# A change to a kernel

A Trainium2 kernel in raw Bass. Each change is traced through the code before it is run; then its result is given, and at the end why.

## The inputs

From the reference program:

~~~python
D_MODEL = 1024
BATCH = 1
SEQ = 256
DEPTH = 2
GLA_HEADS = 4
GLA_DK = 64
GLA_DV = 128
GLA_RANK = 16
GLA_TAU = 16.0
GLA_CHUNK = 64
DIFF_HEADS = 4
DIFF_DH = 64
DIFF_DV = 2 * DIFF_DH
Q_BLOCK = 128
A_QK = GLA_HEADS * GLA_DK
A_V = GLA_HEADS * GLA_DV
B_QK = DIFF_HEADS * 2 * DIFF_DH
B_V = DIFF_HEADS * DIFF_DV
EVEN_IN = 2 * A_QK + 2 * A_V + GLA_RANK + 2 * B_QK + B_V
EVEN_MIX = A_V + B_V
DIL_PATTERNS = ((128, 1), (512, 4), (2048, 16))
DIL_GROUPS = 3
DIL_HEADS = 4
DIL_DH = 128
ODD_IN = DIL_GROUPS * 3 * DIL_HEADS * DIL_DH
ODD_MIX = DIL_HEADS * DIL_DH
D_FF = 2816
CONV_W = 3
EPS = 1e-6
N_EVEN = (DEPTH + 1) // 2
N_ODD = DEPTH // 2
HEAD_DIM = 64
D_MIX = D_MODEL
DN_HEADS = 6
DN_WIDTH = DN_HEADS * HEAD_DIM
FX_HEADS = 6
FX_WIDTH = FX_HEADS * HEAD_DIM
POOL_GROUPS = 4
POOL_WIDTH = D_MIX - DN_WIDTH - FX_WIDTH
POOL_GROUP_DIM = POOL_WIDTH // POOL_GROUPS
POOL_WINDOWS = (2, 4, 8, 16)
CONV_WIDTH = 4
DN_CHUNK = 64
FX_BLOCK = 128
N_EXPERTS = 8
TOP_K = 2
def setup_inputs(seed=0):
    out = dict(first_inputs(seed))
    for name, value in second_inputs(seed + 1).items():
        if name != "x":
            out[name + "_2"] = value
    return out
def setup_inputs(seed=0):
    import zlib
    import numpy as np
    out = dict(_drawn_inputs(seed))
    spreads = {}
    factors = {'ev_gla_gain': 4.326,
     'ev_dq_gain': 3.449,
     'ev_dk_gain': 3.798,
     'ev_lq1': 3.946,
     'ev_lk1': 8.0,
     'ev_diff_gain': 3.469,
     'od_q_gain': 8.0,
     'od_k_gain': 8.0,
     'ffn_conv_b': 4.644,
     'dn_onorm_2': 4.983,
     'fx_qnorm_2': 7.998,
     'fx_knorm_2': 8.0,
     'ev_lk2': 3.254,
     'pool_scale_2': 4.501,
     'norm2_2': 3.708}
    for name, (base, spread) in spreads.items():
        noise = np.random.default_rng([zlib.crc32(name.encode()), seed]).standard_normal(out[name].shape)
        drawn = base * np.exp(spread * noise) if base else spread * noise
        out[name] = __import__('jax').numpy.asarray(drawn.astype(out[name].dtype))
    for name, factor in factors.items():
        out[name] = (out[name] * factor).astype(out[name].dtype)
    return out
~~~

## The kernel

This version passes the check below. Parts that the changes do not touch are left out, as marked.

~~~python
import numpy as np
P = 128
S = 256
NT = S // P
D = 1024
KC = D // P
TW = 256
RING = 6
RAW = 3
SPLIT = 3
HALF = 1024
EPS = 1e-6
NEG = -1e30
D_FF, D_FFE, N_EXP = 2816, 1536, 8
G_FFN = D_FF // TW
G_EXP = D_FFE // TW
PASSES = 2
CH = 64
# ... lines 19 to 25 left out
M2_SUM_HALVES = {7: (0,), 0: (0, 1), 1: (0, 1), 2: (0, 1), 4: (1,), 5: (0, 1), 6: (0, 1)}
M2_UNITS = (3, 4, 5, 0, 1, 2, 6, 7, 8, 9, 10, 11, 12, 13, 14)
# ... lines 28 to 33 stand in the diff
         ("m1_out", M2_OUT), ("moe", 3 * G_EXP * N_EXP)]
BASE = {}
N_TILES = 0
for _n, _k in SIZES:
    BASE[_n] = N_TILES
# ... lines 39 to 50 left out
CST_W = [("ident", 128), ("eps", 1), ("one", 1), ("half", 1), ("blk64", 128), ("ones", 256), ("reset", 512), ("glamask", 128),
# ... lines 52 to 62 left out
def constants():
# ... lines 64 to 89 left out
    for b in (1, 2, 4, 8, 16, 32):
        lo, hi = (pc, fc) if b == 1 else (fc, pc)
# ... lines 92 to 107 left out
def build(nc, w_dram, x_dram, prm_dram, cst_dram, out_dram, stop=None):
# ... lines 109 to 114 left out
    AX = mybir.AxisListType
    ADD, SUB, MUL, MAX, MIN = ALU.add, ALU.subtract, ALU.mult, ALU.max, ALU.min
    X = nc.alloc_sbuf_tensor("X", [P, NT, D], F32)
    HN = nc.alloc_sbuf_tensor("HN", [P, NT, D], F32)
# ... lines 119 to 194 left out
    eps, one, half1 = cst("eps"), cst("one"), cst("half")
    sems = {}
    def sem(name):
        if name not in sems:
            sems[name] = nc.alloc_semaphore(name)
        return sems[name]
# ... lines 201 to 204 left out
    s_in = [sem(f"x_in{t}") for t in range(NT)]
    s_const, s_prm, s_late, s_out = sem("const_in"), sem("params_in"), sem("late_const_in"), sem("out_done")
# ... lines 207 to 209 left out
    def plan(key, bank, tile=None):
        if tile is None:
            n_full[bank] += 1
            uses[key] = (bank, n_use[bank], full[bank], n_full[bank])
        else:
            uses[key] = (bank, n_use[bank], w_used, tile + 1)
        n_use[bank] += 1
# ... lines 217 to 219 left out
        def __call__(self, key, tile=None):
# ... lines 221 to 224 left out
    def await_full(eng, key):
        eng.wait_ge(uses[key][2], uses[key][3])
    def release(ins, key):
        ins.then_inc(free[uses[key][0]], 1)
    def await_free_of(eng, key):
        eng.wait_ge(free[uses[key][0]], uses[key][1] + 1)
    def claim(pe, key):
        b, k = uses[key][:2]
        if k:
            pe.wait_ge(free[b], k)
# ... lines 235 to 243 left out
    def plan_attn_step(i, name, heads, groups, combine, rot, parts="st"):
# ... lines 245 to 257 left out
    def plan_even():
        tiles, rot = Rot([0, 1, 2, 3]), Rot([4, 5, 6, 7])
        for J, name in enumerate(EV_SEQ):
            tiles(("ev", name), BASE["ev_in"] + J)
        scores = lambda h: [("evd", "s", 2 * h, 0), ("evd", "s", 2 * h + 1, 0)]
        for key in [("ev", "la"), ("ev", "kwT"), ("ev", "att", 0), ("ev", "att", 1), ("ev", "ss", 0), ("ev", "ss", 1), *scores(0), *scores(1),
                    ("ev", "kv", 0), ("ev", "kv", 1), ("ev", "kv", 2), ("evd", "t", 0, 0), ("ev", "ss", 2), ("ev", "o", 0),
                    ("evd", "t", 1, 0), ("ev", "o", 1), ("ev", "ss", 3), *scores(2), *scores(3), ("ev", "oT", 0), ("ev", "oT", 1),
                    ("evd", "o", 0), ("evd", "o", 1), ("evd", "t", 2, 0), ("evd", "t", 3, 0)]:
            rot(key)
        plan(("ev", "oT", 2), 7)
        plan(("ev", "oT", 3), 4)
        plan_y("ev", BASE["ev_out"] + EV_OUT - 1)
# ... lines 271 to 297 stand in the diff
    def plan_m2(m):
        t0 = BASE[f"{m}_in"]
        tiles, rot = Rot([0, 1, 2, 3]), Rot([4, 5, 6, 7])
        for J, jj in enumerate(M2_SEQ):
            tiles((m, "in", jj), t0 + J)
# ... lines 303 to 308 left out
        def step_yx(s):
            for r in range(2):
                rot((m, "Y", s, r))
                if s < GD_STEPS:
                    rot((m, "X", s, r))
# ... lines 314 to 368 left out
    MOE_TILES = 3 * MOE_GROUPS
# ... lines 370 to 445 left out
    od = NS()
    a = Carve()
    od.QK = a(24 * 256).rearrange("p (g j c t) -> p g j c t", g=3, j=4, c=2)
    od.V = [v3(a(1024), 2), v3(a(1024), 2)]
    a(ff_n + 2 * gh_n - a.at)
    od.SQ = v3(a(1024), 2)
    od.QN = v3(a(1024), 2)
    od.SM = a(2 * 1152).rearrange("p (u g k) -> p u g k", u=2, g=3)
    od.EX = a(2 * 1152).rearrange("p (u g k) -> p u g k", u=2, g=3)
    a(WL1_AT - a.at)
    od.PT = a(2 * 1152).rearrange("p (u g k) -> p u g k", u=2, g=3)
# ... lines 457 to 481 left out
    m2.S = a(768).rearrange("p (b c v) -> p b c v", b=2, c=3)
# ... lines 483 to 514 left out
    st_ss, st_rs = Stats.get(4), Stats.get(2)
# ... lines 516 to 537 left out
    def bank4(key, n=4):
        return bank(key)[:, 0:n * P].rearrange("p (a b) -> p a b", a=n)
    y_names = {"even": "ev", "odd": "od"}
    resid_of = {}
# ... lines 542 to 570 left out
    half_used = sem("half_used")
# ... lines 572 to 578 left out
    hi_done, lo_done = sem("hi_done"), sem("lo_done")
# ... lines 580 to 601 left out
    def moe_tile(gs, part):
        if part == "down":
            return 3 * gs + 4 if gs < MOE_GROUPS - 1 else MOE_TILES - 1
        return (0 if part == "up0" else 1) if gs == 0 else 3 * gs - (1 if part == "up0" else 0)
# ... lines 606 to 610 left out
    def _(sp):
        x_tiles = x_dram.rearrange("b (t p) d -> p (b t) d", p=P)
        for t in range(NT):
            sp.dma_start(X[:, t, :], x_tiles[:, t, :]).then_inc(s_in[t], 16)
        sp.dma_start(CS[:, 0:N_FIRST], cst_dram[:, 0:N_FIRST]).then_inc(s_const, 16)
        sp.dma_start(PR[:, 0:N_NORM], prm_dram[:, 0:N_NORM]).then_inc(s_const, 16)
        def load(t, slot):
            src = w_dram[t] if isinstance(t, int) else w_dram[bass.ds(t, 1), :, :].rearrange("a p n -> (a p) n")
# ... lines 619 to 625 stand in the diff
        rounds = (n_split - RAW) // RAW
        with sp.Fori(0, rounds) as i:
# ... lines 628 to 633 left out
        def load_experts(p):
            t0 = MOE0 + p * MOE_TILES
            for t in range(t0, t0 + RING if not p else t0):
# ... lines 637 to 642 left out
            with sp.Fori(0, (MOE_TILES - first) // RING) as i:
                for u in range(RING):
                    sp.wait_ge(sem("moe_lo"), RING * i + (p * MOE_TILES + first + u - RING + 1))
                    load(RING * i + (MOE0 + first + u), raw_slot(t0 + first + u))
# ... lines 647 to 654 left out
        for b in (0, 2, 1, 3):
            await_free_of(sp, ("y", last_resid, b))
            t, cols = b // 2, slice((b % 2) * 512, (b % 2 + 1) * 512)
            sp.dma_start(out_tiles[:, t, cols], X[:, t, cols]).then_inc(s_out, 16)
        sp.wait_ge(s_out, 64)
    @block.gpsimd
    def _(pool):
# ... lines 662 to 668 left out
        def mixer2(m):
# ... lines 670 to 691 left out
            pool.tensor_tensor(m2.DEC, m2.DEC, over_heads(negc, 6), ADD).then_inc(sem(m + "_gd"), 1)
# ... lines 693 to 701 left out
    def _(pe):
# ... lines 703 to 709 left out
        def await_half(name, h):
            pe.wait_ge(lo_done, 2 * BASE[name + "_in"] + h + 1)
        def last_norm():
            def turned(t):
                for h in range(2):
                    key = ("norm", 7, 2 * t + h)
                    await_free_of(pe, ("y", resid_of[7], 2 * t + h))
                    claim(pe, key)
                    for k in range(4):
                        ins = pe.transpose(bank(key)[:, k * P:(k + 1) * P], X[:, t, (4 * h + k) * P:(4 * h + k + 1) * P], ident)
                    done(ins, key)
# ... lines 721 to 756 left out
        def in_channel_half(name, j, key, hf, units=2):
# ... lines 758 to 796 left out
        def in_channel(name, j, key, units=2):
# ... lines 798 to 802 left out
        def done(ins, key):
            ins.then_inc(uses[key][2], 1)
        def sums(key, sq, sqname, n, mat, o=0, w=512):
# ... lines 806 to 808 left out
        def attn_step(i, name, heads, groups, combine, scores, src, values, dv, parts="stv"):
# ... lines 810 to 872 left out
        def even():
# ... lines 874 to 940 left out
            def scores(h):
                for j in (h // 2 * 2, h // 2 * 2 + 1):
                    await_free_of(pe, ("ev", f"bqk{j}"))
                for c in range(2):
                    claim(pe, ("evd", "s", 2 * h + c, 0))
                for n, (o, w) in enumerate(((0, P), (P, 256))):
                    for c in range(2):
                        key = ("evd", "s", 2 * h + c, 0)
                        q, k = [ev.QK[half[c], h // 2 * 2 + x, h % 2, :] for x in range(2)]
                        ins = mm(bank(key)[:, o:o + w], q[:, n * P:(n + 1) * P], k[:, 0:w], start=True, stop=True)
                        if n:
                            done(ins, key)
# ... lines 953 to 959 left out
            def values(h):
                await_free_of(pe, ("evd", "t", h, 0))
                await_free_of(pe, ("ev", f"bv{h // 2}"))
                for n in range(NT):
                    key = ("evd", "o", n)
                    if h == 0:
                        claim(pe, key)
                    for kt in range(n + 1):
                        b = n + kt
                        ins = mm(bank(key)[:, h * P:(h + 1) * P], ev.PT[:, h % 2, 0, b * P:(b + 1) * P], ev.BV[:, kt, h * P:(h + 1) * P],
                                 start=(kt == 0), stop=(kt == n))
                    if h == 3:
                        done(ins, key)
# ... lines 973 to 995 left out
            values(2)
            values(3)
# ... lines 998 to 1009 left out
        def odd():
            pe.wait_ge(s_late, 16 * LATE)
            def pair_half(n, q):
                in_pair_half("od", 2 * n, [("od", "in", n, t) for t in range(NT)], q)
            def normed_turned(n):
# ... lines 1015 to 1027 stand in the diff
                    claim(pe, key)
                    q, k, bk = od.QK[:, g, h // 2, h % 2, :], od.QK[:, g, 2 + h // 2, h % 2, :], bank(key)
                    mm(bk[:, 0:P], q[:, 0:P], k[:, 0:P], start=True, stop=True)
                    done(mm(bk[:, P:P + 256], q[:, P:256], k[:, 0:256], start=True, stop=True), key)
            def turned(h):
                pe.wait_ge(sem("od_w"), 2 * h + 2)
                for g in range(3):
                    key = ("od", "t", h, g)
                    claim(pe, key)
# ... lines 1037 to 1053 stand in the diff
            def last_heads():
                h = 2 * (BASE["od_out"] - BASE["od_in"]) + 2
                for tt in range(NT):
                    order = [(k, hf) for k in range(2) for hf in range(2)] if tt == 0 else [(k, hf) for hf in range(2) for k in range(2)]
                    for k, hf in order:
# ... lines 1059 to 1063 left out
                                       slice(tt * P, (tt + 1) * P), False, k == 1)
                        if k and b < 3:
# ... lines 1066 to 1094 stand in the diff
            half = [slice(0, 64), slice(64, 128)]
            G_, GL_, BT_, C_ = m2.ROW[0:6, 0, :], m2.ROW[0:6, 1, :], m2.ROW[0:6, 2, :], m2.ROW2[0:6, 2, :]
# ... lines 1097 to 1106 left out
            def within_chunks(name, src):
# ... lines 1108 to 1110 left out
                for t in range(NT):
                    for g in range(3):
                        for k in range(2):
                            for r in range(2):
                                c = k ^ r
                                cols = slice(t * P + c * CH, t * P + (c + 1) * CH)
# ... lines 1117 to 1128 left out
            def step_m(s):
                for r in range(2):
# ... lines 1131 to 1134 left out
                    await_free_of(pe, (m, "X", s - 1, r) if s > 1 else (m, "M", 0, r))
# ... lines 1136 to 1146 left out
            def turned(name, src, c0):
                for t in range(NT):
                    key = (m, name, t)
                    claim(pe, key)
                    for c in range(3):
                        ins = pe.transpose(bank(key)[:, c * P:(c + 1) * P], src[:, c0 + c, t * P:(t + 1) * P], ident)
                    done(ins, key)
# ... lines 1154 to 1245 left out
            def state_out(n):
                key, t = (m, "vp", n), n // 2
                cols = slice(n * CH, (n + 1) * CH)
# ... lines 1249 to 1254 left out
            def state_read(n):
                key = (m, "o", n // 2)
                cols = slice(n * CH, (n + 1) * CH)
# ... lines 1258 to 1359 left out
        def moe(p):
# ... lines 1361 to 1402 left out
            def up(gs, i):
# ... lines 1404 to 1407 left out
                for half in range(2):
# ... lines 1409 to 1411 left out
                    for k in range(KC // 2):
                        kk = half * (KC // 2) + k
                        cols = slice(k * 512, (k + 1) * 512)
# ... lines 1415 to 1481 left out
        def ffn(name, groups, kind):
# ... lines 1483 to 1488 left out
            def up(gs, i, first=False):
                for half in range(2):
# ... lines 1491 to 1493 left out
                    for c in range(2):
                        b = 4 + 2 * half + c
                        pe.wait_ge(free[b], k0[b] + gs + body * i)
                        for kk in range(KC):
                            if first and half == 0 and c == 0:
                                await_chunk({"ffn0": 1, "ffn1": 3, "ffn2": 5}[name], kk)
# ... lines 1500 to 1543 left out
        pe.wait_ge(s_const, 32)
# ... lines 1545 to 1562 left out
    def _(act):
        A = act.activation
        chain = [0]
        s_act = sem("act_chain")
        def link(ins):
            chain[0] += 1
            ins.then_inc(s_act, 1)
            act.wait_ge(s_act, chain[0])
        def mark(ins):
            chain[0] += 1
            ins.then_inc(s_act, 1)
        def logs():
            act.preload_act_table_set("natural_log_exp_and_others")
        def last_norm():
            def square(t, h):
                await_free_of(act, ("y", resid_of[7], 2 * t + h))
                cols, part = slice(h * 512, (h + 1) * 512), st_ss[:, 2 * t + h:2 * t + h + 1]
                return A(HN[:, t, cols], X[:, t, cols], ACT.Square, scale=D ** -0.5, accum_out=part)
            def root(t, ins):
                part, rs = st_ss[:, 2 * t:2 * t + 2], st_rs[:, t:t + 1]
                link(ins)
                link(A(rs, part[:, 1:2], ACT.Ln, bias=part[:, 0:1]))
                ins = A(rs, rs, ACT.Exp, scale=-0.5)
                ins.then_inc(sem("rstd"), 1)
            def plus_eps(t, ins):
                part = st_ss[:, 2 * t:2 * t + 1]
                link(ins)
                mark(A(part, part, ACT.Identity, bias=eps))
# ... lines 1591 to 1602 left out
            act.wait_ge(sem("rstd"), NT * 8)
            for h in range(2):
# ... lines 1605 to 1610 stand in the diff
                return
# ... lines 1612 to 1625 stand in the diff
                        link(ins)
                        mark(A(part, part, ACT.Identity, bias=eps))
                link(ins)
                rs = st_rs[:, t:t + 1]
                link(A(rs, part, ACT.Ln, bias=st_ss[:, 2 * t:2 * t + 1]))
                A(rs, rs, ACT.Exp, scale=-0.5).then_inc(sem("rstd"), 1)
# ... lines 1632 to 1634 left out
            if n < 7:
                for c in range(KC):
                    b, k = norm_place(c)
                    if k == 0:
# ... lines 1639 to 1645 stand in the diff
                if n == 0:
                    feed(n)(SPLIT - 1)
                if n in ffn_of_norm:
                    act.preload_act_table(ACT.Silu)
                    for k in range(EARLY, SPLIT):
                        hi(ffn_of_norm[n], k, 0)
                return
        def normed_hi(t):
            act.wait_ge(sem("hn"), 2 * (7 * NT + t) + 2)
            A(HNH[:, t, :], HN[:, t, :], ACT.Copy).then_inc(sem("hn_hi"), 1)
        def hi(name, j, i):
            t = BASE[name] + j
            await_raw(act, t, 2 * i)
            if j >= SPLIT:
                act.wait_ge(w_used, t - SPLIT + 1 + 2 * RAW * i)
            else:
# ... lines 1662 to 1668 stand in the diff
                    await_full(act, ("od", "o", 3))
            A(WH[:, j % SPLIT, :], tile_ap(t), ACT.Copy).then_inc(hi_done, 2)
        def ffn_ahead(mixer):
            n = norm_after[mixer]
            for k in range(EARLY if n in ffn_of_norm else 0):
                hi(ffn_of_norm[n], k, 0)
        def hi_half(name, h):
            t0 = BASE[name + "_in"]
            await_raw(act, t0 + h // 2)
            if h >= SPLIT:
                u = h - SPLIT
                if u % 2:
                    act.wait_ge(w_used, t0 + u // 2 + 1)
# ... lines 1682 to 1686 left out
        def squares(src, sq, name):
            A(sq, src, ACT.Square).then_inc(sem(name), 1)
        def rsqrt(key, rs, name, scale, o=0, w=512):
# ... lines 1690 to 1692 left out
            A(rs[:, o:o + w], rs[:, o:o + w], ACT.Exp, scale=-0.5).then_inc(sem(name), 1)
        def attn_step(i, name, heads, groups, combine, SM, EX, PT, parts="et"):
            if i < heads and "e" in parts:
                for c in range(combine):
# ... lines 1697 to 1705 left out
                    for n, sl in enumerate((slice(0, P), slice(P, 384))):
                        j = 2 * u + n
                        ins = A(EX[:, b, :, sl], SM[:, u % 2, :, sl], ACT.Exp, bias=st_mx[:, j:j + 1],
                                accum_out=st_sum[:, j:j + 1])
# ... lines 1710 to 1718 left out
        def out_norm(name, t, heads, width, sq, sname):
            key = (name, "o", t)
            await_full(act, key)
            for h in range(heads):
                ins = A(sq[:, t, h * width:(h + 1) * width], bank(key)[:, h * width:(h + 1) * width], ACT.Square,
                        accum_out=st_o[:, t * 8 + h:t * 8 + h + 1])
# ... lines 1725 to 1727 left out
            A(st_or[:, o], st_or[:, o], ACT.Exp, scale=-0.5).then_inc(sem(sname), 1)
# ... lines 1729 to 1742 left out
        def even():
# ... lines 1744 to 1758 left out
            def exps(h):
                for c in range(2):
                    u = 2 * h + c
                    act.wait_ge(sem("evd_mx"), u + 1)
                    if h >= 2 and c == 0:
                        act.wait_ge(sem("evd_w"), h - 1)
                    for n, sl in enumerate((slice(0, P), slice(P, 384))):
                        j = 2 * u + n
                        ins = A(ev.EX[:, u % 4, 0, sl], ev.SM[:, u % 2, 0, sl], ACT.Exp, bias=st_mx[:, j:j + 1], accum_out=st_sum[:, j:j + 1])
                    ins.then_inc(sem("evd_e"), 1)
            def turned(h):
                key = ("evd", "t", h, 0)
                await_full(act, key)
                release(A(ev.PT[:, h % 2, 0, :], bank(key)[:, 0:384], ACT.Copy), key)
# ... lines 1773 to 1794 left out
            A(ev.T1, ev.T1, ACT.Ln, bias=one).then_inc(sem("ev_a"), 1)
# ... lines 1796 to 1798 left out
            A(ev.ENB, ev.B, ACT.Exp, scale=-1.0 / 16).then_inc(sem("ev_a"), 1)
            act.wait_ge(sem("ev_b"), 2)
            A(ev.EW, ev.EW, ACT.Exp, scale=1.0 / 16).then_inc(sem("ev_a"), 1)
# ... lines 1802 to 1842 left out
            exps(2)
# ... lines 1844 to 1846 left out
            exps(3)
            next_tile(12)
            copy_half(ev.BV, ("ev", "bv1"), 1)
            turned(2)
            fd(29)
            turned(3)
# ... lines 1853 to 1858 left out
            ffn_ahead("ev")
        def odd():
# ... lines 1861 to 1867 stand in the diff
                for t in range(NT):
                    key = ("od", "in", n, t)
                    await_full(act, key)
# ... lines 1871 to 1881 stand in the diff
                    await_full(act, key)
                    dst = od.QK[:, g, 2 * k:2 * k + 2, :, t * P:(t + 1) * P].rearrange("p j c t -> p (j c) t")
                    release(A(dst, bank4(key), ACT.Copy, scale=gain), key)
            def exps(h):
                attn_step(h, "od", 4, 3, 1, od.SM, od.EX, od.PT, "e")
            def turned(h):
                attn_step(h + 1, "od", 4, 3, 1, od.SM, od.EX, od.PT, "t")
# ... lines 1889 to 1921 stand in the diff
        def mixer2(m, l):
            fd = feed(4 + 2 * l)
# ... lines 1924 to 1932 left out
            link(A(RA, abf[0:6, :], ACT.Abs, bias=prm(f"dtb{l}")[0:6, :]))
            link(A(RA, RA, ACT.Exp, scale=-1.0))
            A(RA, RA, ACT.Ln, bias=one[0:6, :]).then_inc(ra, 1)
            A(BT, abf[32:38, :], ACT.Copy).then_inc(ra, 1)
            link(A(RC, abf[64:70, :], ACT.Copy))
            link(A(RF, RC, ACT.Abs, bias=prm(f"fb{l}")[0:6, :]))
            link(A(RF, RF, ACT.Exp, scale=-1.0))
            A(RF, RF, ACT.Ln, bias=one[0:6, :]).then_inc(ra, 1)
# ... lines 1941 to 1955 left out
            def beta():
# ... lines 1957 to 1959 left out
                A(BT, BT, ACT.Identity, scale=0.5, bias=half1[0:6, :]).then_inc(ra, 1)
# ... lines 1961 to 1982 left out
            def decays():
                act.wait_ge(sem(m + "_gd"), 2)
                A(m2.DEC, m2.DEC, ACT.Exp).then_inc(sem(m + "_dec"), 1)
                act.wait_ge(sem(m + "_egb_in"), 32)
                A(m2.EGB, m2.EGB, ACT.Exp).then_inc(sem(m + "_egb"), 1)
# ... lines 1988 to 2004 left out
            def out_square(t):
                key = (m, "o", t)
                await_full(act, key)
                A(m2.OSQ[:, t, :], bank(key)[:, 0:384], ACT.Square).then_inc(sem(m + "_osq"), 1)
            def out_root(t):
# ... lines 2010 to 2012 left out
                A(st_or[:, o], st_or[:, o], ACT.Exp, scale=-0.5).then_inc(sem(m + "_ors"), 1)
# ... lines 2014 to 2101 left out
        def router():
            act.wait_ge(sem("r_mx"), 1)
            for t in range(NT):
                ins = A(mo.EX[:, t * 8:t * 8 + 8], mo.LG[:, t * 8:t * 8 + 8], ACT.Exp, bias=st_mx[:, t:t + 1],
                        accum_out=st_sum[:, t:t + 1])
            ins.then_inc(sem("r_e"), 1)
        def moe(p):
# ... lines 2109 to 2115 left out
            def hi(tile, i):
                await_raw(act, w0 + tile, 3 * BODY // RING * i)
                if tile >= SPLIT:
                    act.wait_ge(w_used, w0 + tile - SPLIT + 1 + 3 * BODY * i)
                elif tile == 0:
                    act.wait_ge(w_used, w0)
                elif tile == 1:
                    await_full(act, ("router", "logits"))
                else:
                    await_full(act, ("moe", p, "gsl"))
                A(EWH[tile % SPLIT][:, :], tile_ap(w0 + tile), ACT.Copy).then_inc(sem("moe_hi"), 1)
# ... lines 2127 to 2133 left out
            for hf in range(2):
                for c in range(KC):
                    key = ("moe", p, "gx", hf, c)
                    if c % 2 == 0:
                        await_full(act, key)
                        release(A(mo.XG[:, c, 4 * hf:4 * hf + 4, :].rearrange("p e s -> p (e s)"), bank(key)[:, :], ACT.Copy,
                                  scale=g[:, 7 * KC + c:7 * KC + c + 1]), key)
# ... lines 2141 to 2179 left out
            for hf in range(2):
# ... lines 2181 to 2184 left out
                A(YH[:, hf * 512:(hf + 1) * 512], PS[4 + hf][:, :], ACT.Copy, scale=mo.GSL[:, N_EXP - 1:N_EXP]).then_inc(sem("moe_yh_last"), 1)
# ... lines 2186 to 2270 left out
    def _(dve):
        TT, TS, STT = dve.tensor_tensor, dve.tensor_scalar, dve.scalar_tensor_tensor
        chain = [0]
        s_dve = sem("dve_chain")
        def mark(ins):
            chain[0] += 1
            ins.then_inc(s_dve, 1)
            return chain[0]
        def after(n):
            dve.wait_ge(s_dve, n)
        def link(ins):
            after(mark(ins))
        def prep():
            dve.wait_ge(s_prm, 32)
            link(TT(st_lamp, prm("lq"), prm("lk"), MUL))
            dve.tensor_reduce(st_lam, v3(st_lamp, 2), AX.X, ADD).then_inc(sem("prep"), 1)
# ... lines 2287 to 2297 left out
        def last_norm():
# ... lines 2299 to 2302 left out
            def added(b):
                key = ("y", resid_of[7], b)
                await_full(dve, key)
                xs = X[:, b // 2, (b % 2) * 512:(b % 2 + 1) * 512]
                release(TT(xs, xs, PS[b][:, :], ADD), key)
            for b in range(3):
                added(b)
            dve.wait_ge(sem("rstd"), NT * 7 + 1)
            for b in range(2):
                await_free_of(dve, ("y", resid_of[7], b))
            for h in range(2):
                cols = slice(h * 512, (h + 1) * 512)
                TS(HN[:, 0, cols], X[:, 0, cols], st_rs[:, 0:1], None, MUL).then_inc(sem("hn"), 1)
# ... lines 2316 to 2318 left out
            normed_lo(0, 0)
        def norm(n):
# ... lines 2321 to 2326 stand in the diff
                    cols = slice(h * 512, (h + 1) * 512)
                    TS(HN[:, t, cols], X[:, t, cols], st_rs[:, t:t + 1], None, MUL).then_inc(sem("hn"), 1)
            g = prm("norm")
            if n == 0:
                dve.wait_ge(s_const, 32)
# ... lines 2332 to 2350 left out
        def normed_lo(p, t):
            dve.wait_ge(sem("hn_hi"), NT * p + t + 1)
            TT(HNL[t][:, :], HN[:, t, :], HNH[:, t, :].bitcast(F32), SUB).then_inc(sem("hn_lo"), 1)
# ... lines 2354 to 2357 left out
        def lo_half(name, h):
            dve.wait_ge(hi_done, 2 * BASE[name + "_in"] + h + 1)
# ... lines 2360 to 2379 left out
        def attn_step(i, name, heads, groups, combine, SM, EX, WC, masks, row=None):
# ... lines 2381 to 2441 left out
        def even():
# ... lines 2443 to 2462 left out
            def softmax(h):
                for c in range(2):
                    u = 2 * h + c
                    key = ("evd", "s", u, 0)
                    if u >= 2:
                        dve.wait_ge(sem("evd_e"), u - 1)
                    await_full(dve, key)
                    release(TT(ev.SM[:, u % 2, 0, :], bank(key)[:, 0:384], cst("cmask"), ADD), key)
                    await_free_of(dve, key)
                    for n, sl in enumerate((slice(0, P), slice(P, 384))):
                        j = 2 * u + n
                        ins = dve.tensor_reduce(st_mx[:, j:j + 1], ev.SM[:, u % 2, 0, sl], AX.X, MAX, negate=True)
                    ins.then_inc(sem("evd_mx"), 1)
# ... lines 2476 to 2507 left out
            dve.tensor_tensor_scan(ev.B, cst("reset"), ev.MN, 0.0, MUL, ADD).then_inc(sem("ev_b"), 1)
# ... lines 2509 to 2553 left out
            softmax(2)
# ... lines 2555 to 2557 left out
            softmax(3)
# ... lines 2559 to 2569 left out
        def odd():
            fd = feed(2)
            fd(5)
# ... lines 2573 to 2586 stand in the diff
                    await_free_of(dve, key)
                    dve.sem_inc(sem("od_qn"), 1)
            def softmax(h):
                attn_step(h, "od", 4, 3, 1, od.SM, od.EX, None, lambda g: dm[:, g, :])
            def divided(h):
                dve.wait_ge(sem("od_e"), h + 1)
                link(dve.reciprocal(st_ri[:, 2 * h:2 * h + 2], st_sum[:, 2 * h:2 * h + 2]))
                for n, sl in enumerate((slice(0, P), slice(P, 384))):
                    ex = od.EX[:, h % 2, :, sl]
# ... lines 2596 to 2619 stand in the diff
            lo("ffn1", 0, 0)
            for h in (2, 3):
                out_lo_of(h)
            resid("od")
        def mixer2(m, l):
# ... lines 2625 to 2630 left out
            link(TS(R1, R1, prm(f"dtb{l}")[0:6, :], 0.0, ADD, MAX))
            link(TT(R1, R1, R0, ADD))
            link(TS(R1, R1, st_nea[0:6, l:l + 1], None, MUL))
            link(dve.tensor_tensor_scan(G_, cst("reset")[0:6, 0:256], R1, 0.0, MUL, ADD))
# ... lines 2635 to 2638 left out
            link(TS(R1, R2, prm(f"fb{l}")[0:6, :], 0.0, ADD, MIN))
# ... lines 2640 to 2643 left out
            def normed(k):
                j = M2_SUM_ORDER[k]
                dve.wait_ge(sem(m + "_rs"), k + 1)
                key = (m, "in", j)
                for c in M2_SUM_HALVES[j]:
                    u = 2 * j + c
                    rs = m2.RS[:, k % 2, c * 256:(c + 1) * 256]
                    if j < 3:
                        ins = STT(m2.QKN[:, u, :], m2.Y[:, u, :], 1.0 if u < 3 else 0.125, rs, MUL, MUL)
                    else:
                        gain = st_gain[:, 2 + l:3 + l] if u < 12 else prm(f"fxk{l}")
                        ins = STT(m2.FQK[:, u - 9, :], bank(key)[:, c * 256:(c + 1) * 256], gain, rs, MUL, MUL)
                n = mark(ins)
                after(n)
                dve.sem_inc(sem(m + "_nu"), 1)
                if j >= 3:
                    dve.sem_inc(free[uses[key][0]], 1)
# ... lines 2661 to 2685 left out
            def update(s):
                for r in range(2):
                    key = (m, "Y", s, r)
                    await_full(dve, (m, "X", s, r) if s < GD_STEPS else key)
# ... lines 2690 to 2764 left out
            def out_sums(t):
                dve.wait_ge(sem(m + "_osq"), t + 1)
                dve.tensor_reduce(st_o[:, t * 8:t * 8 + 6], h3(m2.OSQ[:, t, :]), AX.X, ADD).then_inc(sem(m + "_oss"), 1)
# ... lines 2768 to 2861 left out
        def router():
# ... lines 2863 to 2866 left out
            dve.wait_ge(sem("rstd"), NT * 8)
            release(TT(t2(LG), t2(bank(key)[:, 0:16]), bc(st_rs[:, 0:2], 2, 8), MUL), key)
            await_free_of(dve, key)
            dve.tensor_reduce(st_mx[:, 0:2], t2(LG), AX.X, MAX, negate=True).then_inc(sem("r_mx"), 1)
# ... lines 2871 to 2911 left out
        def moe(p):
# ... lines 2913 to 2947 left out
            def expert_out(e, i):
                dve.wait_ge(sem("moe_yh"), (N_EXP - 1) * p + e + 1 + 2 * i)
                gate = mo.GSL[:, e:e + 1] if isinstance(i, int) else mo.GSL[:, bass.ds(2 * i + e, 1)]
                for hf in range(2):
                    cols = slice(hf * 512, (hf + 1) * 512)
                    STT(YL[hf][:, :], PS[4 + hf][:, :], gate, YH[:, cols].bitcast(F32), MUL, SUB).then_inc(free[4 + hf], 1)
# ... lines 2954 to 2986 left out
        def ffn(name, groups, kind):
# ... lines 2988 to 2994 left out
            def joined(half, gs, i):
                for c in range(2):
                    b = 4 + 2 * half + c
                    dve.wait_ge(sem(name + "_low"), 4 * gs + 2 * half + c + 1 + 4 * body * i)
                    TT(ff.U[:, gs % 2, half, c, :], ff.U[:, gs % 2, half, c, :], PS[b][:, 0:256], ADD).then_inc(free[b], 1)
# ... lines 3000 to 3070 left out
def pack_params(v):
# ... lines 3072 to 3076 left out
    def cols(a, n):
# ... lines 3078 to 3110 left out
def pack_weights(v):
    w = np.zeros((N_TILES, P, KC * TW), np.float32)
    def put_in(t, mat, cols, at=0):
        a = mat[:, cols]
        w[t].reshape(P, KC, TW)[:, :, at:at + a.shape[1]] = a.reshape(KC, P, a.shape[1]).transpose(1, 0, 2)
    def put_pair(t, mat, cols):
        a = mat[:, cols].reshape(2, KC // 2, P, 2 * TW)
        for j in range(2):
            w[t + j] = a[j].transpose(1, 0, 2).reshape(P, KC * TW)
    def put_out(t, mat, chunks):
        for k, c in enumerate(chunks):
            w[t].reshape(P, 2, D)[:, k] = mat[c * P:(c + 1) * P]
    def span(o, n=TW):
        return slice(o, o + n)
    m, b = v["ev_w_in"][0], BASE["ev_in"]
    put_in(b, m, span(1536, 16))
    for j, o in enumerate([0, 256, 1024, 1280, 1552, 2064, 512, 768, 1808, 2320, 2576, 2832]):
        put_in(b + 1 + j, m, span(o))
# ... lines 3129 to 3135 stand in the diff
        m, b = v["w_in_2"][l], BASE[f"m{l}_in"]
        units = [span(o, P) for o in list(range(0, 1152, P)) + list(range(1548, 2316, P))]
# ... lines 3138 to 3140 left out
        for k, o in enumerate((1536, 1542, 2700)):
            put_in(at[7], m, span(o, 6), P + 32 * k)
# ... lines 3143 to 3145 left out
        put_in(at[8], m, span(1152))
        put_in(at[9], m, span(1408, P))
        put_in(at[9], m, span(2316, P), P)
        put_in(at[10], m, span(2444))
        put_in(at[11], m, span(2706))
        for j in range(M2_OUT):
            put_out(BASE[f"m{l}_out"] + j, v["w_out_2"][l], M2_OUT_CHUNKS[2 * j:2 * j + 2])
# ... lines 3153 to 3164 left out
    groups = G_EXP * N_EXP
    for g in range(groups):
        e, cols = g // G_EXP, span(g % G_EXP * TW)
# ... lines 3168 to 3189 left out
~~~

## The check

Each version is built for the chip and then run in the instruction-level simulator with its race detector on. The run must end, and the outputs must be finite and agree with the reference within bounds. A version can fail by a data race, a semaphore race, a deadlock, NaN or inf, wrong values, a read of memory that it has not written, or a refusal by the build. The simulator fills memory that was never written with NaN and refuses most reads of bytes that still belong to an earlier tile.

## Change 1, to the kernel above

~~~diff
--- before.py
+++ after.py
@@ -28,6 +28,7 @@
 EV_IN, EV_OUT = 13, 4
 EV_SEQ = ("ar", "aq", "ak", "ag0", "ag1", "bqk0", "bqk1", "av0", "av1", "bqk2", "bqk3", "bv0", "bv1")
 OD_IN, OD_OUT = 18, 2
+OD_PAIRS = (0, 1, 3, 4, 6, 7, 2, 5, 8)
 M2_IN, M2_OUT = 12, 4
 SIZES = [("ev_in", EV_IN), ("ev_out", EV_OUT), ("ffn0", 3 * G_FFN), ("od_in", OD_IN), ("od_out", OD_OUT),
          ("ffn1", 3 * G_FFN), ("m0_in", M2_IN), ("m0_out", M2_OUT), ("ffn2", 3 * G_FFN), ("m1_in", M2_IN),
@@ -271,27 +272,31 @@
     def plan_odd():
         t0 = BASE["od_in"]
         rot = Rot([0, 1, 2, 3, 4, 5, 6, 7])
-        for n in range(9):
+        for n in range(7):
             rot(("od", "in", n, 0))
             rot(("od", "in", n, 1), t0 + 2 * n + 1)
-            if n % 3:
+            if n:
                 for t in range(NT):
                     rot(("od", "tr", n - 1, t))
         def plan_heads(what, h, banks):
             for g in range(3):
                 plan(("od", what, h, g), banks[g])
-        plan_heads("s", 0, (6, 7, 0))
+        plan(("od", "in", 7, 0), 2)
+        plan(("od", "in", 7, 1), 3, t0 + 15)
+        plan_heads("s", 0, (4, 5, 0))
         plan_heads("s", 1, (1, 4, 5))
-        plan_heads("t", 0, (6, 0, 1))
-        plan_heads("s", 2, (4, 5, 7))
-        plan(("od", "o", 0), 2)
-        plan_heads("t", 1, (6, 0, 1))
-        plan_heads("s", 3, (4, 5, 7))
-        plan(("od", "o", 1), 6)
-        plan_heads("t", 2, (4, 5, 7))
-        plan_heads("t", 3, (4, 5, 7))
-        plan(("od", "o", 2), 6)
-        plan(("od", "o", 3), 4)
+        plan_heads("t", 0, (0, 6, 7))
+        plan_heads("s", 2, (1, 4, 5))
+        plan(("od", "in", 8, 0), 6)
+        plan(("od", "in", 8, 1), 7, t0 + 17)
+        plan_heads("t", 1, (0, 2, 3))
+        plan_heads("s", 3, (1, 4, 5))
+        plan(("od", "o", 0), 4)
+        plan(("od", "o", 1), 5)
+        plan_heads("t", 2, (1, 6, 7))
+        plan_heads("t", 3, (7, 6, 4))
+        plan(("od", "o", 2), 5)
+        plan(("od", "o", 3), 6)
         plan_y("od", BASE["od_out"] + OD_OUT - 1)
     GD_STEPS = 5
     M2_OT = [(4, 5), (3,), (0, 1), (2,)]
@@ -619,7 +624,7 @@
             sp.dma_start(W[:, slot, :], src).then_inc(w_full[slot], 16)
         for t in range(RAW):
             load(t, t)
-            if t == 0:
+            if t == 1:
                 sp.dma_start(PR[:, N_NORM:N_PRM], prm_dram[:, N_NORM:N_PRM]).then_inc(s_prm, 16)
                 sp.dma_start(CS[:, N_FIRST:N_SECOND], cst_dram[:, N_FIRST:N_SECOND]).then_inc(s_prm, 16)
         n_split = min(n_tiles, MOE0)
@@ -1015,13 +1020,13 @@
                 for t in range(NT):
                     key = ("od", "tr", n, t)
                     claim(pe, key)
-                    pe.wait_ge(sem("od_qn"), 2 * (n - n // 3) + t + 1)
+                    pe.wait_ge(sem("od_qn"), 2 * n + t + 1)
                     for h in range(4):
                         ins = pe.transpose(bank(key)[:, h * P:(h + 1) * P], od.QN[:, t, h * P:(h + 1) * P], ident)
                     done(ins, key)
             def scores(h):
                 for g in range(3):
-                    for n in (3 * g, 3 * g + 1):
+                    for n in (2 * g, 2 * g + 1):
                         for t in range(NT):
                             await_free_of(pe, ("od", "tr", n, t))
                     key = ("od", "s", h, g)
@@ -1037,17 +1042,19 @@
                     for b in range(3):
                         ins = pe.transpose(bank(key)[:, b * P:(b + 1) * P], od.EX[:, h % 2, g, b * P:(b + 1) * P], ident)
                     done(ins, key)
-            def values(h):
+            def values(h, groups=range(3)):
                 key = ("od", "o", h)
-                claim(pe, key)
-                for g in range(3):
+                if groups[0] == 0:
+                    claim(pe, key)
+                for g in groups:
                     for t in range(NT):
-                        await_free_of(pe, ("od", "in", 3 * g + 2, t))
+                        await_free_of(pe, ("od", "in", 6 + g, t))
                     await_free_of(pe, ("od", "t", h, g))
                     for kt in range(NT):
                         ins = mm(bank(key)[:, kt * P:256], od.V[g][:, kt, h * P:(h + 1) * P], od.PT[:, h % 2, g, kt * 256:256 + kt * P],
                                  start=(g == 0 and kt == 0), stop=(g == 2 and kt == NT - 1), skip_group_check=True)
-                done(ins, key)
+                if groups[-1] == 2:
+                    done(ins, key)
             def out_head(h):
                 await_free_of(pe, ("od", "o", h))
                 out_chunk("od", h, h, first=(h == 0))
@@ -1066,29 +1073,39 @@
                             done(ins, ("y", "od", b))
                         if b == 3:
                             ins.then_inc(w_used if k else half_used, 1)
-            for n in range(8):
+            for n in range(6):
                 for q in range(4):
                     pair_half(n, q)
-                    if q == 0 and n % 3:
+                    if q == 0 and n:
                         normed_turned(n - 1)
+            pair_half(6, 0)
+            normed_turned(5)
+            pair_half(6, 1)
+            pair_half(6, 2)
+            scores(0)
+            pair_half(6, 3)
+            pair_half(7, 0)
+            scores(1)
+            pair_half(7, 1)
+            turned(0)
+            pair_half(7, 2)
+            scores(2)
+            pair_half(7, 3)
             pair_half(8, 0)
-            normed_turned(7)
+            turned(1)
             pair_half(8, 1)
-            scores(0)
+            scores(3)
             pair_half(8, 2)
-            scores(1)
             pair_half(8, 3)
-            turned(0)
-            scores(2)
-            values(0)
-            turned(1)
-            scores(3)
-            values(1)
+            for h in range(2):
+                values(h, (0, 1))
+            for h in range(2):
+                values(h, (2,))
+            turned(2)
             out_head(0)
-            turned(2)
-            out_head(1)
             turned(3)
             values(2)
+            out_head(1)
             values(3)
             last_heads()
         def mixer2(m, l):
@@ -1605,6 +1622,21 @@
                 cols = slice(h * 512, (h + 1) * 512)
                 A(HN[:, 1, cols], X[:, 1, cols], ACT.Copy, scale=st_rs[:, 1:2]).then_inc(sem("hn"), 1)
             normed_hi(1)
+        def first_norm():
+            act.wait_ge(s_in[0], 16)
+            for h in range(2):
+                cols, part = slice(h * 512, (h + 1) * 512), st_ss[:, h:h + 1]
+                ins = A(HN[:, 0, cols], X[:, 0, cols], ACT.Square, scale=D ** -0.5, accum_out=part)
+                if h == 0:
+                    link(ins)
+                    act.wait_ge(s_const, 32)
+                    mark(A(part, part, ACT.Identity, bias=eps))
+            link(ins)
+            link(A(st_rs[:, 0:1], part, ACT.Ln, bias=st_ss[:, 0:1]))
+            A(st_rs[:, 0:1], st_rs[:, 0:1], ACT.Exp, scale=-0.5).then_inc(sem("rstd"), 1)
+            act.wait_ge(sem("first_sum"), 1)
+            link(A(st_rs[:, 1:2], st_ss[:, 2:3], ACT.Ln, scale=1.0 / D, bias=eps))
+            A(st_rs[:, 1:2], st_rs[:, 1:2], ACT.Exp, scale=-0.5).then_inc(sem("rstd"), 1)
         def norm(n):
             if n == 7:
                 last_norm()
@@ -1612,14 +1644,11 @@
             if n in mixer_of_norm and n:
                 feed(n)(SPLIT - 1)
                 logs()
-            for t in range(NT):
-                if n == 0:
-                    act.wait_ge(s_in[t], 16)
-                    if t == 0:
-                        act.wait_ge(s_const, 32)
+            if n == 0:
+                first_norm()
+            for t in range(NT if n else 0):
                 for h in range(2):
-                    if n:
-                        await_free_of(act, ("y", resid_of[n], 2 * t + h))
+                    await_free_of(act, ("y", resid_of[n], 2 * t + h))
                     cols, part = slice(h * 512, (h + 1) * 512), st_ss[:, 2 * t + h:2 * t + h + 1]
                     ins = A(HN[:, t, cols], X[:, t, cols], ACT.Square, scale=D ** -0.5, accum_out=part)
                     if h == 0:
@@ -1639,7 +1668,7 @@
                         await_full(act, ("norm", n, b))
                     else:
                         act.wait_ge(sem("ht_lo"), 4 * n + b + 1)
-                    if n == 0 and c == 4:
+                    if n == 0 and c == 2:
                         feed(n)(1)
                     A(HTH[:, c, :], bank(("norm", n, b))[:, k * 256:(k + 1) * 256], ACT.Copy,
                       scale=g[:, n * KC + c:n * KC + c + 1]).then_inc(sem("ht_hi"), 1)
@@ -1662,7 +1691,7 @@
                 if prev_mixer[name] != "od":
                     await_full(act, (prev_mixer[name], "oT", 3))
                 elif j == 0:
-                    await_full(act, ("od", "tr", 7, 1))
+                    await_full(act, ("od", "tr", 5, 1))
                 elif j == 1:
                     act.wait_ge(sem("od_e"), 4)
                 else:
@@ -1861,7 +1890,7 @@
             fd = feed(2)
             def values(g):
                 for t in range(NT):
-                    key = ("od", "in", 3 * g + 2, t)
+                    key = ("od", "in", 6 + g, t)
                     await_full(act, key)
                     release(A(od.V[g][:, t, :], bank(key)[:, :], ACT.Copy), key)
             def roots(n):
@@ -1871,11 +1900,11 @@
                     squares(bank(key)[:, :], od.SQ[:, t, :], "od_sq")
                 for t in range(NT):
                     o = slice(4 * t, 4 * t + 4)
-                    act.wait_ge(sem("od_ss"), 2 * (n - n // 3) + t + 1)
+                    act.wait_ge(sem("od_ss"), 2 * n + t + 1)
                     link(A(st_or[:, o], st_o[:, o], ACT.Ln, scale=1.0 / 128, bias=eps))
                     A(st_or[:, o], st_or[:, o], ACT.Exp, scale=-0.5).then_inc(sem("od_rs"), 1)
             def gained(n):
-                g, k = divmod(n, 3)
+                g, k = divmod(n, 2)
                 gain = prm("odk") if k else st_gain[:, 1:2]
                 for t in range(NT):
                     key = ("od", "tr", n, t)
@@ -1889,33 +1918,37 @@
             def out_hi_of(h):
                 await_full(act, ("od", "o", h))
                 out_hi(A(HTH[:, h, :], bank(("od", "o", h))[:, 0:256], ACT.Copy))
-            for n in range(8):
+            for n in range(6):
                 fd(4 * n + 2)
-                if n % 3:
+                if n:
                     gained(n - 1)
                 fd(4 * n + 5)
-                if n % 3 < 2:
-                    roots(n)
-                else:
-                    values(n // 3)
+                roots(n)
+            fd(26)
+            gained(5)
+            fd(29)
+            values(0)
+            exps(0)
+            fd(32)
+            turned(0)
+            fd(33)
+            exps(1)
             fd(34)
-            gained(7)
+            values(1)
+            turned(1)
+            fd(35)
+            exps(2)
             fd(36)
-            exps(0)
+            exps(3)
+            fd(37)
             values(2)
-            fd(37)
-            turned(0)
-            exps(1)
             out_hi_of(0)
+            out_hi_of(1)
+            turned(2)
             fd(38)
-            turned(1)
-            exps(2)
-            exps(3)
-            out_hi_of(1)
+            turned(3)
+            hi("ffn1", 0, 0)
             fd(39)
-            hi("ffn1", 0, 0)
-            turned(2)
-            turned(3)
             for h in (2, 3):
                 out_hi_of(h)
             hi("ffn1", 1, 0)
@@ -2321,6 +2354,10 @@
             if n == 7:
                 last_norm()
                 return
+            if n == 0:
+                dve.wait_ge(s_in[1], 16)
+                link(TT(HN[:, 1, :], X[:, 1, :], X[:, 1, :], MUL))
+                dve.tensor_reduce(st_ss[:, 2:3], HN[:, 1, :], AX.X, ADD).then_inc(sem("first_sum"), 1)
             for t in range(NT):
                 dve.wait_ge(sem("rstd"), NT * n + t + 1)
                 for h in range(2):
@@ -2573,14 +2610,14 @@
             dm = cst("dmask").rearrange("p (g k) -> p g k", g=3)
             def normed(n):
                 h4 = lambda ap: ap.rearrange("p (h v) -> p h v", h=4)
-                u = 2 * (n - n // 3)
+                u = 2 * n
                 for t in range(NT):
                     dve.wait_ge(sem("od_sq"), u + t + 1)
                     dve.tensor_reduce(st_o[:, 4 * t:4 * t + 4], h4(od.SQ[:, t, :]), AX.X, ADD).then_inc(sem("od_ss"), 1)
                 for t in range(NT):
                     dve.wait_ge(sem("od_rs"), u + t + 1)
                     if n:
-                        await_full(dve, ("od", "tr", n - 1 if n % 3 else n - 2, t))
+                        await_full(dve, ("od", "tr", n - 1, t))
                     key = ("od", "in", n, t)
                     ins = TT(h4(od.QN[:, t, :]), h4(bank(key)[:, :]), bc(st_or[:, 4 * t:4 * t + 4], 2, P), MUL)
                     release(ins, key)
@@ -2596,24 +2633,25 @@
                     TS(ex, ex, st_ri[:, 2 * h + n:2 * h + n + 1], None, MUL).then_inc(sem("od_w"), 1)
             def out_lo_of(h):
                 out_lo(("od", "o", h), h, 1)
-            for n in range(8):
+            for n in range(6):
                 fd(4 * n + 5)
-                if n % 3 < 2:
-                    normed(n)
-            fd(35)
+                normed(n)
+            fd(29)
             dve.wait_ge(s_late, 16 * LATE)
             softmax(0)
-            fd(36)
+            fd(31)
             divided(0)
             softmax(1)
-            fd(37)
+            fd(33)
             divided(1)
             softmax(2)
+            fd(35)
+            divided(2)
+            softmax(3)
+            fd(36)
+            divided(3)
+            fd(37)
             out_lo_of(0)
-            softmax(3)
-            fd(38)
-            divided(2)
-            divided(3)
             out_lo_of(1)
             fd(39)
             await_full(dve, ("od", "t", 3, 2))
@@ -3129,7 +3167,7 @@
     for j in range(EV_OUT):
         put_out(BASE["ev_out"] + j, v["ev_w_out"][0], (2 * j, 2 * j + 1))
     for n in range(9):
-        put_pair(BASE["od_in"] + 2 * n, v["od_w_in"][0], span(2 * n * TW, 2 * TW))
+        put_pair(BASE["od_in"] + 2 * n, v["od_w_in"][0], span(2 * OD_PAIRS[n] * TW, 2 * TW))
     for j in range(OD_OUT):
         put_out(BASE["od_out"] + j, v["od_w_out"][0], (2 * j, 2 * j + 1))
     for l in range(2):
~~~

### Trace

1. Hunks, in order.
- `OD_PAIRS` orders nine weight pairs.
- `plan_odd`: rot for n = 0..6, then fixed banks for in7, in8, s, t and o.
- SP: the second parameter load moves to t == 1.
- PE: `od_qn` count 2n+t+1, `scores` over (2g, 2g+1), `values(h, groups)`, new pair/attention order.
- ACT: `first_norm`, `feed(0)(1)` at c == 2, `hi` waits on tr 5, new `odd` order with `hi("ffn1", 0, 0)` ahead of `fd(39)`.
- DVE: squares of X tile 1 into HN, sem `first_sum`, new `odd` order.
- `pack_weights`: span by `OD_PAIRS[n]`.

2. First norm. ACT waits s_in[0], squares X tile 0 in two halves, links the first, waits s_const before `bias=eps`, and links the second before Ln. DVE waits s_in[1], writes HN[:,1,:], links, then reduces into st_ss[:,2:3] and increments `first_sum`. ACT waits for 1 and takes Ln with scale 1/D and bias eps. Do ACT and DVE meet in HN? ACT touches tile 0 only, and DVE overwrites HN tile 1 after rstd 2, which follows its own reduce. rstd receives two increments, as NT*n+t+1 expects. The writer of each st_ss column precedes its read. The operands are fp32 in SBUF and legal.

3. Weights. n = 0..5 take pairs 0, 1, 3, 4, 6, 7 (q and k of groups 0, 1, 2), so `divmod(n, 2)` gives the right g, k. n = 6, 7, 8 take pairs 2, 5, 8, the values of groups 0, 1, 2, matching `("od", "in", 6 + g, t)`. `od_ss` and `od_qn` end at 2*5+1+1 = 12, and twelve increments occur.

4. Banks. The rotation gives in5 banks 2,3; tr4 4,5; in6 6,7; tr5 0,1. Per bank afterwards:
- 0: s0g2, t0g0, t1g0.
- 1: s1g0, s2g0, s3g0, t2g0.
- 2 and 3: in7, then t1g1 / t1g2.
- 4: s0g0, s1g1, s2g1, s3g1, o0, t3g2.
- 5: s0g1, s1g2, s2g2, s3g2, o1, o2.
- 6: t0g1, in8, t2g1, t3g1, o3.
- 7: t0g2, in8, t2g2, t3g0.

PE issues in exactly that order per bank: s0 inside pair 6, s1/t0/s2 inside pair 7, t1/s3 inside pair 8. No attention key shares a bank with the open pair. in7's second key expects w_used t0+16 and in8's t0+18, the counts after tiles t0+15 and t0+17.

5. Split `values`. o0 (bank 4) and o1 (bank 5) start with g = 0, kt = 0 over all 256 columns. The g = 2 calls come later with start False, and nothing else starts in these banks. The Trainium skill (PSUM page) says that a first matmul clears the bits of its own bank, so separate banks leave both sums intact. `done` is issued only with group 2.

6. Deadlock? Half h of the weights can be split once half h-3 is used.
- ACT `fd(29)` needs half 26, pair_half(6,2), which precedes `scores(0)`.
- `values(0)` needs half 27, already fed.
- `fd(32)` needs 29, pair_half(7,1). That lies behind scores(1), which needs softmax(0), run on DVE after its `fd(29)`.
- PE `turned(0)` needs divided(0), after DVE `fd(31)`; hi 31 comes from ACT `fd(32)`.
- ACT `fd(34)` needs 31, behind scores(2), which softmax(1) frees.
- ACT `turned(1)` needs pair_half(8,0), half 32, and banks 2,3 from values(1).
- ACT `fd(36)` needs 33; scores(3) needs softmax(2).
- turned(3) needs bank 4, that is DVE `out_lo_of(0)`, which follows ACT's `out_hi_of(0)`.

Each has its supplier ahead of it, so no cycle is seen.

7. Buffer reuse. exps(2) writes EX[0] after ACT turned(0) saw the h = 0 transposes full; exps(3) does so after turned(1). turned(2) rewrites PT[0] after `out_hi_of(0)` waited for o0, and turned(3) follows `out_hi_of(1)`. SM[0] is rewritten by softmax(2) after divided(0) waited od_e 1. HTH is first overwritten after values(2) saw in8 full, so all pair projections are over. QN's last reader is now tr 5, the key in `await_full(act, ("od", "tr", 5, 1))`.

8. The moved `hi("ffn1", 0, 0)`. ACT now runs `fd(38)`, `turned(3)`, `hi("ffn1", 0, 0)`, `fd(39)`. `hi` ends in `.then_inc(hi_done, 2)`, and hi_done is a plain running count. DVE's `lo_half` waits `dve.wait_ge(hi_done, 2 * BASE[name + "_in"] + h + 1)`. Let B = BASE["od_in"]. od has 18 + 2 tiles, so halves 0..39, and `last_heads` begins at half 2*18+2 = 38. After `fd(38)`, hi_done = 2B+39. Half 39 of lo waits for 2B+40. The ffn1 tile raises it to 2B+41 before ACT has split half 39, so the wait passes early. Only afterwards does ACT write half 39's high part, taking the count to 2B+42.

9. Does another line hold DVE back? DVE runs `out_lo_of(1)`, then `fd(39)`. The first needs o1 and `out_hi_of(1)`, both ahead of ACT's turned(2). Half 39's raw data is resident early. The slot's previous user, half 36, is consumed in out_head(0), before PE's turned(3). No printed wait ties DVE to ACT's half 39 write. The body of `feed` and the rest of `lo_half` are left out, but the printed wait is the one that carries this dependency. DVE would read the high slot (still half 36's content) while ACT writes it. The removed order had `fd(39)` first, which kept the count in tile order.

10. Weighing. Numbering, banks and queue order appear sound. The hi_done count is out of order on every schedule: DVE's read of half 39's high part is not ordered after ACT's write. All increments come from ACT in order, so the detector should first meet this as a memory conflict on the high-part slot. Without a detector it would appear as wrong low parts for the last output half. The forecast is a data race.

Verdict before the run: it fails with a data race (chance of passing: 6 in 100).

### Result

The version failed with a data race.

~~~text
RaceCondition: Single-core race (core 0)
READ(MWH_50) without proper synchronization with prior op WRITE(MWH_50) which is Activation instruction #419, but this READ is only synchronized with Activation instructions through #418.
Prior Instruction I-10692 : ACT Activation wait:S[half_used]>=36 out=[dt.float32r@MWH_50_set:[[3072, 128], [1, 1024]]] in=[dt.float32@W_set+1024:[[12288, 128], [1, 1024]], 0, 1, 0] func=ActivationFunctionType.Copy  update:S[hi_done]++1
Current Instruction I-13848 : DVE TensorTensor wait:S[hi_done]>=140 out=[dt.float32r@MWL_51_set:[[3072, 128], [1, 1024]]] in=[dt.float32@W_set+1024:[[12288, 128], [1, 1024]], dt.float32@MWH_50_set:[[3072, 128], [1, 1024]]] op=AluOpType.subtract  update:S[lo_done]++1
~~~

## Trying a fix

Steps 8 to 10 found this fault. With B = 50, DVE I-13848's wait for hi_done 140 is half 39's threshold 2B+40. ACT I-10692 is its late writer into MWH_50, #419; the read is ordered only through #418. Tile order must return.

~~~diff
--- before.py
+++ after.py
@@ -1948,6 +1948,6 @@
             fd(38)
             turned(3)
+            fd(39)
             hi("ffn1", 0, 0)
-            fd(39)
             for h in (2, 3):
                 out_hi_of(h)
~~~

Half 39 now takes hi_done from 139 to 140 before the ffn1 tile adds 2, so DVE's wait names its writer again. No new cycle is seen: half 39 waits for half_used 36, given in out_head(0), which PE runs before turned(3), and ACT is already past turned(3). The totals stay the same. The remaining risk is a second fault in the new bank or buffer order that the first one hid, since some buffer placements are left out. Chance of passing: 85 in 100.

The patched version passed the check.

The run confirms that restoring tile order cures the race; the patched version was not run on a chip. Only one order is put back: the patch gives up the change's placing of `hi("ffn1", 0, 0)` before `fd(39)`, and the rest of the change stays. That `out_head(0)` supplies `half_used` 36 rests on the left-out body of `out_chunk`, so it is likely. The hunks passed together; none was tested alone.

## Why change 1 failed

The rule comes from the code: a threshold on a shared running count covers a producer that raises it only if the count cannot reach the threshold without that producer's increment. Increments that the threshold needs in any case may change places among themselves; here one that it did not plan for, the 2 of the ffn1 tile, came in ahead of the producer's. Before the change ACT ran `fd(39)` ahead of `hi("ffn1", 0, 0)`, and that order alone protected the read.

A chip would be exposed too. The Trainium skill (Trainium Architecture — The Big Picture) calls the engines independent processors that synchronize only through semaphores, so DVE may subtract half 36's old high part or a partly written one. No chip run is shown.

The trace in hindsight. The forecast before the run was right, and step 8 decided it. Step 9's "Half 39's raw data is resident early" was a guess, and the step rested on left-out parts of `feed` and `lo_half`; the message confirms that nothing else held DVE back. Step 6's claim that bank 4 waits for `out_lo_of(0)` also rested on left-out code. The patched version keeps the banks, split `values`, `first_norm` and remaining order of steps 2 to 7, so those doubts are settled for the simulator only.

To carry over. When a change moves a producer that raises a shared running semaphore, recompute the count after each increment in the new order and compare it with every consumer's threshold, especially where whole tiles add 2 and halves add 1.
